# Two-layer trunk mixing gated convolution, pooling and dilated cached attention

A Trainium2 kernel in raw Bass, and a series of changes to it. Each change is traced through the code, then its result is given.

The kernel carries a transposed residual `xT` through `DEPTH` = 2 layers, with SP, PE, ACT and DVE each running its own instruction stream. PE, ACT and DVE walk the same static `SCHEDULE` inside a `Fori` over layers, while SP issues the weight and cache loads from an unrolled Python loop. PE writes PSUM: inside the layers, transposes go through `ptr`, projections through the three-deep ring `pj`, statistics through `ps`, and rotations and pooled products through `prt`. ACT evacuates banks, computes Exp and Ln and issues the small stores, and DVE does the remaining arithmetic. Order comes from cumulative semaphores: `upto` waits for `l * per[name] + n`, and paired `_full` and `_free` counts hand each PSUM buffer back and forth.

## The inputs

The reference program's inputs, by name, type and shape:

~~~text
x_prompt: float32 [1, 256, 1024]
x_sample: float32 [8, 1, 1024]
state_conv: float32 [2, 8, 30, 384]
state_pool: float32 [2, 8, 15, 256]
cache_k_win: float32 [2, 8, 2048, 6, 64]
cache_v_win: float32 [2, 8, 2048, 6, 64]
norm_g: float32 [2, 1024]
w_in: float32 [2, 1024, 3200]
conv_w: float32 [2, 31, 384]
conv_b: float32 [2, 384]
ln_g: float32 [2, 384]
ln_b: float32 [2, 384]
pool_w: float32 [2, 4, 64, 64]
pool_scale: float32 [2, 256]
q_norm_g: float32 [2, 64]
k_norm_g: float32 [2, 64]
w_out: float32 [2, 1024, 1024]
~~~

## The kernel

This version passes the check below. Parts that the changes do not touch are left out, as marked.

~~~python
from contextlib import ExitStack
import numpy as np
import concourse.bass as bass
from concourse import mybir
F32 = mybir.dt.float32
ALU = mybir.AluOpType
ACT = mybir.ActivationFunctionType
AX = mybir.AxisListType
P = 128
DEPTH, D_MODEL, SEQ, NS, PAST = 2, 1024, 256, 8, 2048
C_CONV, C_POOL, C_ATT, HD = 384, 256, 384, 64
NH = C_ATT // HD
CONV_W, POOL_BUF, POOL_WINDOWS = 31, 15, (2, 4, 8, 16)
DILATIONS, KEYS = (1, 4, 16), 128
EPS = 1e-6
D_IN = 3 * C_CONV + 2 * C_POOL + 4 * C_ATT
T = SEQ + NS
KD = D_MODEL // P
CT, PT_, AT = C_CONV // P, C_POOL // P, C_ATT // P
TAIL = CONV_W - 1
PER_S = P // NS
SCALE = float(HD) ** -0.5
MASKED = -1e30
GATHER = []
# ... lines 25 to 29 left out
SLOTS = sum(g[2] for g in GATHER)
NEW = SLOTS
SCORE_CUTS = [(0, 7), (7, 14), (14, SLOTS)]
COL = {}
# ... lines 34 to 38 left out
ROW_CW = 0
ROW_CB = CONV_W * CT
ROW_LG = ROW_CB + CT
ROW_LB = ROW_LG + CT
ROW_PS = ROW_LB + CT
ROW_NG = ROW_PS + PT_
ROW_QN = ROW_NG + KD
ROW_KN = ROW_QN + 1
ROWS = ROW_KN + 1
PROJ = [("q", t, "wq", t * P) for t in range(AT)]
# ... lines 49 to 56 left out
NPROJ = len(PROJ)
PIDX = {(g, t): n for n, (g, t, _, _) in enumerate(PROJ)}
RING = 3
NRING = NPROJ + KD
assert NRING % RING == 0
SCHEDULE = ["par", "st0", "st1", "rms"]
for _n in range(9):
# ... lines 64 to 66 left out
_side = {
    9: [("vtok", 0), "rep"],
    10: [("vtok", 1), ("score", 0)],
    11: ["qb", "kb"],
    12: [("soft", 0), "vb", ("score", 1)],
    13: [("probT", 0), ("ktok", 0), ("sscore", 0)],
    14: [("out", 0), ("soft", 1), ("score", 2), ("conv", 0, 6), ("sscore", 1)],
    15: [("probT", 1), ("ktok", 1), ("conv", 6, 12), "sconv"],
    16: [("out", 1), ("soft", 2), ("score", 3), ("conv", 12, 18), ("sscore", 2)],
    17: [("probT", 2), ("conv", 18, 27), "ssoft0"],
    18: [("out", 2), ("soft", 3), ("score", 4), ("conv", 27, 33), "ssoft1"],
    19: [("probT", 3), ("conv", 33, 42)],
    20: [("out", 3), ("soft", 4), ("score", 5), ("conv", 42, 51), "spv"],
    21: [("probT", 4), ("conv", 51, 60)],
    22: [("out", 4), ("soft", 5), ("conv", 60, 66), "pool"],
    23: [("probT", 5), ("conv", 66, 75)],
    24: [("out", 5), ("conv", 75, 84), "poolw", ("conv", 84, 93)],
}
for _n in range(9, NPROJ):
    SCHEDULE.append(("proj", _n))
    SCHEDULE += _side[_n]
SCHEDULE += ["tails", "ln"] + [("wout", m) for m in range(KD)]
TR = {}
for _s in SCHEDULE:
    if _s in ("par", "st0", "st1", "qb", "kb", "vb") or (isinstance(_s, tuple) and _s[0] in ("vtok", "ktok", "probT")):
        TR[_s] = len(TR)
    if _s == "tails":
        for _x in ("conv_p", "conv_s", "pool_ps"):
            TR[_x] = len(TR)
NTR = len(TR)
ST = {}
# ... lines 98 to 103 left out
NST = len(ST)
NRT = 2 * AT + PT_
PAIRS = DEPTH * NS
PAIRS_A, PAIRS_B, PAIRS_C = 2, 2, 2
PAIRS_IN = PAIRS_A + PAIRS_B + PAIRS_C
XROUNDS = 5
def multiplicity(off):
    return sum((off >= 0) & (off % d == 0) & (off <= d * KEYS) for d in DILATIONS)
def constants():
    f = np.float32
    half = HD // 2
# ... lines 115 to 122 left out
    for m in range(P):
        rot[m + half if m % HD < half else m - half, m] = -1.0 if m % HD < half else 1.0
    def log_of(c):
        return np.where(c > 0, np.log(np.maximum(c, 1)), MASKED).astype(f)
    i, j = part[:, None], np.arange(SEQ)[None, :]
# ... lines 128 to 144 left out
def trunk_program(nc, ins, const, const_at, outs):
    (y_prompt, y_sample, o_conv_p, o_pool_p, o_k_p, o_v_p, o_conv_s, o_pool_s, o_k_s, o_v_s) = outs
    with ExitStack() as ctx:
        def sb(name, shape):
            return ctx.enter_context(nc.sbuf_tensor(name, shape, F32))
        def bank(name):
            return ctx.enter_context(nc.psum_tensor(name, [P, 512], F32))
        def sem(name):
            return ctx.enter_context(nc.semaphore(name))
        cst = sb("cst", [P, const.shape[1]])
        C = {name: cst[:, a:b] for name, (a, b) in const_at.items()}
# ... lines 156 to 219 left out
        per = {}
        def counted(name, n):
            s = sem(name)
            per[name] = n
            return s, name
        S = {}
        for name, n in dict(
                par_in=10 * 16, st_in=2 * 16, pw_in=4 * 16, wq_q=16, wq_k=16, wq_v=16, wq_b=16, wq_c=16,
                wa_val=16, wa_glu=16, wa_gate=16, wo_0=16, wo_1=16, k_in=3 * NS * 16, v_in=3 * NS * 16,
                v_out=16, k_out=16, new_out=2 * 16, tail_out=4 * 16, state_out=2 * 16,
                pj_full=NRING, pj_free0=NRING // RING, pj_free1=NRING // RING, pj_free2=NRING // RING,
                tr_full=NTR, tr_free=NTR, st_full=NST, st_free=NST, rt_full=NRT, rt_free=NRT,
                sc_full=NH, sc_free=NH, o_full=NH, o_free=AT,
                xsq=1, r_h_ok=1, h_ok=1, qk_raw=2 * AT, qk_r=2 * AT, qk_ok=2 * AT,
                v_raw=AT, rep_ok=3, exp_ok=CT + AT + CT + PT_, u_ok=CT, sig_c_ok=AT, sig_a_ok=CT, sig_b_ok=PT_,
                nmax_ok=NH, p_raw=NH, p_ok=NH, ks_used=1, ssub=1, sexp=1, spm_ok=1, conv_ok=93, yc_ok=1,
                ysq=1, rstd_ok=1, z_ok=1, zexp=1, b_val_ok=PT_, pd_ok=1,
                mix_a=1, mix_b=PT_, mix_c=AT, mix_s=1, xT_ok=KD).items():
            S[name] = sem(name)
            per[name] = n
        const_in, x_in = sem("const_in"), sem("x_in")
        bulk_out, y_out = sem("bulk_out"), sem("y_out")
        zeroed, x_turned, x_copied = sem("zeroed"), sem("x_turned"), sem("x_copied")
        y_turned, y_copied = sem("y_turned"), sem("y_copied")
        dve_done = sem("dve_done")
        block = ctx.enter_context(nc.Block())
        def upto(eng, l, name, n):
            eng.wait_ge(S[name], l * per[name] + n)
        def last_layer(eng, l, name):
            if not isinstance(l, int) or l > 0:
                eng.wait_ge(S[name], l * per[name])
        def ring_free(eng, l, n):
            eng.wait_ge(S[f"pj_free{n % RING}"], l * (NRING // RING) + n // RING)
        cache = {"k": ins["cache_k_win"], "v": ins["cache_v_win"]}
        @block.sync
        def _(sp):
            sp.dma_start(x_tok[:, 0:2 * D_MODEL].rearrange("p (r d) -> p r d", r=2),
                         ins["x_prompt"].rearrange("b (r p) d -> p (b r) d", p=P)).then_inc(x_in, 16)
            sp.dma_start(x_tok[0:NS, 2 * D_MODEL:3 * D_MODEL],
                         ins["x_sample"].rearrange("s t d -> (s t) d")).then_inc(x_in, 16)
            sp.dma_start(cst[:, :], const).then_inc(const_in, 16)
            def bulk_pairs(first, count):
                n = (PAST - 1) * C_ATT
                with sp.Fori(0, count) as i:
                    for kind, out in (("k", o_k_s), ("v", o_v_s)):
                        src = cache[kind].rearrange("l s t h d -> (l s) (t h d)")[bass.ds(first + i, 1)]
                        dst = out.rearrange("l s t h d -> (l s) (t h d)")[bass.ds(first + i, 1)]
                        sp.dma_start(dst[:, 0:n].rearrange("o (c e f) -> (o c) e f", c=16, f=PAST - 1),
                                     src[:, C_ATT:].rearrange("o (c e f) -> (o c) e f", c=16, f=PAST - 1))\
                            .then_inc(bulk_out, 16)
            def one(name, l):
                return ins[name][bass.ds(l, 1)]
            def gather(kind, l, name):
                at = 0
                for lo, d, n in GATHER:
                    for s in range(NS):
                        rows = one(f"cache_{kind}_win", l)[:, s, lo:lo + d * n * PER_S]
                        rows = rows.rearrange("o (a b e) h d -> (o a) b e (h d)", a=PER_S, e=d)[:, :, 0, :]
                        sp.dma_start(kv[s * PER_S:(s + 1) * PER_S, at:at + n, :], rows).then_inc(S[name], 16)
                    at += n
            def weights(l, buf, at, w_name, c0, n, name):
                sp.dma_start(buf[:, :, at:at + n],
                             one(w_name, l)[:, :, c0:c0 + n].rearrange("o (k p) n -> p (o k) n", p=P))\
                    .then_inc(S[name], 16)
            for l in range(DEPTH):
                last_layer(sp, l, "tr_full")
                for r0, name, pat in ((ROW_CW, "conv_w", "o w (t c) -> (o w t) c"), (ROW_CB, "conv_b", "o (t c) -> (o t) c"),
                                      (ROW_LG, "ln_g", "o (t c) -> (o t) c"), (ROW_LB, "ln_b", "o (t c) -> (o t) c"),
                                      (ROW_PS, "pool_scale", "o (t c) -> (o t) c"), (ROW_NG, "norm_g", "o (t c) -> (o t) c")):
                    src = one(name, l).rearrange(pat, c=P)
                    sp.dma_start(prow[r0:r0 + src.shape[0], :], src).then_inc(S["par_in"], 16)
                for r0, name in ((ROW_QN, "q_norm_g"), (ROW_KN, "k_norm_g")):
                    for h in range(2):
# ... lines 293 to 308 left out
                weights(l, wa, C_CONV, "w_in", COL["a_glu"], C_CONV, "wa_glu")
                sp.wait_ge(x_copied, XROUNDS)
                last_layer(sp, l, "st_full")
                gather("k", l, "k_in")
# ... lines 313 to 318 left out
                upto(sp, l, "pj_full", 9)
                weights(l, wq, 2 * C_POOL, "w_in", COL["c_gate"], C_ATT, "wq_c")
                weights(l, wq, 0, "w_in", COL["b_val"], 2 * C_POOL, "wq_b")
                bulk_pairs(l * PAIRS_IN + PAIRS_A, PAIRS_B)
                upto(sp, l, "ks_used", 1)
                gather("v", l, "v_in")
                upto(sp, l, "pj_full", PIDX[("a_gate", CT - 1)] + 1)
                for h in range(2):
                    weights(l, wa, h * 512, "w_out", h * 512, 512, f"wo_{h}")
                bulk_pairs(l * PAIRS_IN + PAIRS_A + PAIRS_B, PAIRS_C)
            bulk_pairs(DEPTH * PAIRS_IN, PAIRS - DEPTH * PAIRS_IN)
            sp.wait_ge(bulk_out, 16 * 2 * PAIRS)
            for name in ("v_out", "k_out", "new_out", "tail_out", "state_out"):
                sp.wait_ge(S[name], DEPTH * per[name])
            sp.wait_ge(y_out, 32)
        @block.tensor
        def _(pe):
            def turn(out, in_, rows):
                return nc.tensor.transpose(out, in_, C["ident"][0:rows, 0:rows])
            pe.wait_ge(const_in, 16)
            pe.wait_ge(x_in, 32)
            for u in range(XROUNDS):
                if u >= 2:
                    pe.wait_ge(x_copied, u - 1)
                out = (psc, po)[u % 2]
                if u < 4:
# ... lines 345 to 348 left out
                else:
                    for k in range(KD):
                        col = 2 * D_MODEL + k * P
                        last = turn(out[:, k * NS:(k + 1) * NS], x_tok[0:NS, col:col + P], NS)
                last.then_inc(x_turned, 1)
            with pe.Fori(0, DEPTH) as l:
                def tr_use(step):
                    upto(pe, l, "tr_free", TR[step])
                for step in SCHEDULE:
                    kind = step[0] if isinstance(step, tuple) else step
                    if kind == "par":
                        upto(pe, l, "par_in", per["par_in"])
                        tr_use(step)
                        turn(ptr[:, 0:ROWS], prow[:, :], ROWS).then_inc(S["tr_full"], 1)
                    elif kind == "st0":
                        upto(pe, l, "st_in", per["st_in"])
# ... lines 365 to 396 left out
                    elif kind == "norm":
# ... lines 398 to 401 left out
                        upto(pe, l, "rt_free", i)
                        nc.tensor.matmul(prt[:, 0:T], C["rot"], qg[:, i % 2, :], start=True, stop=True).then_inc(S["rt_full"], 1)
                    elif kind in ("vtok", "ktok"):
                        j = step[1]
# ... lines 406 to 462 left out
                    elif kind == "poolw":
                        upto(pe, l, "pd_ok", 1)
                        upto(pe, l, "pw_in", per["pw_in"])
                        for t in range(PT_):
                            upto(pe, l, "rt_free", 2 * AT + t)
                            nc.tensor.matmul(prt[:, 0:T], pw[:, t, :], pd[:, t, :], start=True, stop=True)\
                                .then_inc(S["rt_full"], 1)
                    elif kind == "tails":
                        tr_use("conv_p")
# ... lines 472 to 483 left out
                    elif kind == "ln":
# ... lines 485 to 489 left out
                        upto(pe, l, "ysq", 1)
                        upto(pe, l, "st_free", ST["var"])
                        for t in range(CT):
                            last = nc.tensor.matmul(ps[:, 0:T], C["ones"], hT[:, t, :], start=(t == 0), stop=(t == CT - 1))
                        last.then_inc(S["st_full"], 1)
                    elif kind == "wout":
                        m = step[1]
                        n = NPROJ + m
                        if m == 0:
                            upto(pe, l, "mix_b", per["mix_b"])
                            upto(pe, l, "mix_c", per["mix_c"])
                            upto(pe, l, "mix_s", 1)
                            upto(pe, l, "mix_a", 1)
                        if m % 4 == 0:
                            upto(pe, l, f"wo_{m // 4}", 16)
                        ring_free(pe, l, n)
                        for k in range(KD):
                            last = nc.tensor.matmul(pj[n % RING][:, 0:T], wa[:, k, m * P:(m + 1) * P], mix[:, k, :],
                                                    start=(k == 0), stop=(k == KD - 1))
                        last.then_inc(S["pj_full"], 1)
            pe.wait_ge(S["xT_ok"], DEPTH * KD)
            for u in range(XROUNDS):
                if u >= 2:
                    pe.wait_ge(y_copied, u - 1)
                out = (psc, po)[u % 2]
                r, k0 = u // 2, 4 * (u % 2)
                if u < 4:
                    for k in range(4):
                        last = turn(out[:, k * P:(k + 1) * P], xT[:, k0 + k, r * P:(r + 1) * P], P)
                    last.then_inc(y_turned, 1)
                else:
                    for k in range(4):
                        turn(out[0:NS, k * P:(k + 1) * P], xT[:, k, SEQ:T], P)
                    for k in range(4):
                        last = turn(ptr[0:NS, k * P:(k + 1) * P], xT[:, 4 + k, SEQ:T], P)
                    last.then_inc(y_turned, 1)
        GATES = [(g, t) for g, t, _, _ in PROJ if g in ("a_glu", "c_gate", "a_gate", "b_gate")]
        GATE_SEM = {"a_glu": "u_ok", "c_gate": "sig_c_ok", "a_gate": "sig_a_ok", "b_gate": "sig_b_ok"}
        def wait_gate(eng, l, e):
            group, t = GATES[e]
            upto(eng, l, GATE_SEM[group], t + 1)
        @block.scalar
        def _(act):
            A = nc.scalar.activation
            nc.scalar.preload_act_table_set("natural_log_exp_and_others")
            act.wait_ge(const_in, 16)
            act.wait_ge(x_copied, XROUNDS)
            with act.Fori(0, DEPTH) as l:
                def tell(ins, name, n):
                    ins.then_inc(S[name], 1)
                    upto(act, l, name, n)
                def rsqrt_of(dst, src, scale, free_n, ok_sem, n):
                    tell(A(dst, src, ACT.Ln, scale=scale, bias=C["eps"]), "st_free", free_n)
                    tell(A(dst, dst, ACT.Exp, scale=-0.5), ok_sem, n)
                for step in SCHEDULE:
                    kind = step[0] if isinstance(step, tuple) else step
                    if kind == "st0":
                        upto(act, l, "tr_full", TR[step] + 1)
                        tell(nc.scalar.copy(u_smp[:, 0:2, :, 0:TAIL],
                                            ptr[:, 0:480].rearrange("p (t s w) -> p t s w", t=2, s=NS)), "tr_free", TR[step] + 1)
                    elif kind == "st1":
                        upto(act, l, "tr_full", TR[step] + 1)
                        nc.scalar.copy(u_smp[:, 2, :, 0:TAIL], ptr[:, 0:240].rearrange("p (s w) -> p s w", s=NS))
                        tell(nc.scalar.copy(p_smp[:, :, :, 0:POOL_BUF],
                                            ptr[:, 240:480].rearrange("p (t s w) -> p t s w", t=2, s=NS)), "tr_free", TR[step] + 1)
                    elif kind == "rms":
                        last_layer(act, l, "xT_ok")
                        tell(A(mix[:, :, :], xT[:, :, :], ACT.Square), "xsq", 1)
                        upto(act, l, "st_full", ST[step] + 1)
                        rsqrt_of(r_h[:, :], ps[:, 0:T], 1.0 / D_MODEL, ST[step] + 1, "r_h_ok", 1)
                    elif kind == "proj":
# ... lines 561 to 565 left out
                        if group in "qk":
# ... lines 567 to 571 left out
                            if i == 0:
                                upto(act, l, "tr_free", TR["par"] + 1)
                            tell(A(qg[:, i % 2, :], src, ACT.Copy, scale=gain), "qk_raw", i + 1)
                            act.sem_inc(free, 1)
                        elif group == "v":
                            tell(nc.scalar.copy(vT[:, t, :], src), "v_raw", t + 1)
                            act.sem_inc(free, 1)
                        elif group in ("a_glu", "c_gate", "a_gate", "b_gate"):
                            e = GATES.index((group, t))
                            if e >= 2:
                                wait_gate(act, l, e - 2)
                            tell(A(ex[:, e % 2, :], src, ACT.Exp, scale=-1.0), "exp_ok", e + 1)
                        elif group == "b_val":
                            nc.scalar.copy(p_ext[:, t, POOL_BUF:], src[:, 0:SEQ])
                            tell(nc.scalar.copy(p_smp[:, t, :, POOL_BUF], src[:, SEQ:T]), "b_val_ok", t + 1)
                            act.sem_inc(free, 1)
                    elif kind == "norm":
                        i = step[1]
                        upto(act, l, "st_full", ST[step] + 1)
                        rsqrt_of(r_qk[:, i % 2, :], ps[:, 0:T], 1.0 / HD, ST[step] + 1, "qk_r", i + 1)
                    elif kind in ("vtok", "ktok"):
                        j = step[1]
                        tok, out, name = (v_tok, o_v_p, "v_out") if kind == "vtok" else (k_tok, o_k_p, "k_out")
                        if j == 0:
                            last_layer(act, l, name)
                        upto(act, l, "tr_full", TR[step] + 1)
                        tell(nc.scalar.copy(tok[:, j, :], ptr[:, 0:C_ATT]), "tr_free", TR[step] + 1)
                        if j == 1:
                            act.dma_start(out[bass.ds(l, 1)].rearrange("l b (r p) h d -> p (l b r) (h d)", p=P),
                                          tok[:, :, :]).then_inc(S[name], 16)
                    elif kind == "rep":
                        upto(act, l, "qk_ok", 2 * AT)
                        for i, src in enumerate((qk[:, 0:AT], qk[:, AT:2 * AT], vT[:, :])):
                            tell(nc.scalar.copy(rep[:, i, :, :].rearrange("p t (s a) -> p t s a", s=NS),
                                                src[:, :, SEQ:T, None].to_broadcast([P, AT, NS, PER_S])), "rep_ok", i + 1)
                    elif kind in ("kb", "vb"):
                        j = 0 if kind == "kb" else 1
                        if kind == "kb":
                            last_layer(act, l, "new_out")
                        upto(act, l, "tr_full", TR[step] + 1)
                        tell(nc.scalar.copy(kvb[:, j, :], ptr[:, 0:C_ATT]), "tr_free", TR[step] + 1)
                        out = (o_k_s, o_v_s)[j]
                        act.dma_start(out[bass.ds(l, 1), :, PAST - 1].rearrange("l s h d -> (l s) (h d)"),
                                      kvb[0:P:PER_S, j, :]).then_inc(S["new_out"], 16)
                    elif kind == "soft":
                        h = step[1]
                        upto(act, l, "nmax_ok", h + 1)
                        A(sc[:, h % 2, 0:P], sc[:, h % 2, 0:P], ACT.Exp, bias=nmax[:, h % 2, 0:1],
                          accum_out=lsum[:, h % 2, 0:1])
                        tell(A(sc[:, h % 2, P:3 * P], sc[:, h % 2, P:3 * P], ACT.Exp, bias=nmax[:, h % 2, 1:2],
                               accum_out=lsum[:, h % 2, 1:2]), "p_raw", h + 1)
                    elif kind == "probT":
                        h = step[1]
                        if h >= 2:
                            upto(act, l, "o_full", h - 1)
                        upto(act, l, "tr_full", TR[step] + 1)
                        tell(nc.scalar.copy(pT[:, h % 2, :], ptr[:, 0:3 * P]), "tr_free", TR[step] + 1)
                    elif kind == "ssoft1":
                        upto(act, l, "ssub", 1)
                        tell(A(spr[:, :, :], ssc[:, :, :], ACT.Exp), "sexp", 1)
                    elif kind == "tails":
                        last_layer(act, l, "tail_out")
                        for name, copies in (("conv_p", ((t_conv_p, ptr[0:TAIL, 0:C_CONV], o_conv_p, "l b w c -> (l b w) c", None),)),
                                             ("conv_s", ((t_conv_s, ptr[0:NS, 0:C_CONV], o_conv_s, None, TAIL - 1),)),
                                             ("pool_ps", ((t_pool_p, ptr[0:POOL_BUF, 0:C_POOL], o_pool_p, "l b w c -> (l b w) c", None),
                                                          (t_pool_s, ptr[0:NS, C_POOL:2 * C_POOL], o_pool_s, None, POOL_BUF - 1)))):
                            upto(act, l, "tr_full", TR[name] + 1)
                            for dst, src, _, _, _ in copies:
                                last = nc.scalar.copy(dst[:, :], src)
                            tell(last, "tr_free", TR[name] + 1)
                            for dst, _, out, pat, row in copies:
                                o = out[bass.ds(l, 1)].rearrange(pat) if pat else \
                                    out[bass.ds(l, 1), :, row].rearrange("l s c -> (l s) c")
                                act.dma_start(o, dst[:, :]).then_inc(S["tail_out"], 16)
                    elif kind == "ln":
                        upto(act, l, "yc_ok", 1)
# ... lines 648 to 651 left out
                        upto(act, l, "z_ok", 1)
                        tell(A(hT[:, CT:2 * CT, :], yc[:, :, :], ACT.Exp, scale=-1.0), "zexp", 1)
            for u in range(XROUNDS):
                act.wait_ge(y_turned, u + 1)
                src = (psc, po)[u % 2]
                r, k0 = u // 2, 4 * (u % 2)
                if u < 4:
                    nc.scalar.copy(x_tok[:, r * D_MODEL + k0 * P:r * D_MODEL + (k0 + 4) * P], src[:, :]).then_inc(y_copied, 1)
                else:
                    nc.scalar.copy(x_tok[0:NS, 2 * D_MODEL:2 * D_MODEL + 512], src[0:NS, :])
                    nc.scalar.copy(x_tok[0:NS, 2 * D_MODEL + 512:3 * D_MODEL], ptr[0:NS, :]).then_inc(y_copied, 1)
            act.wait_ge(y_copied, XROUNDS)
            act.dma_start(y_prompt.rearrange("b (r p) d -> p (b r) d", p=P),
                          x_tok[:, 0:2 * D_MODEL].rearrange("p (r d) -> p r d", r=2)).then_inc(y_out, 16)
            act.dma_start(y_sample.rearrange("s t d -> (s t) d"), x_tok[0:NS, 2 * D_MODEL:3 * D_MODEL]).then_inc(y_out, 16)
        @block.vector
        def _(dve):
            V = nc.vector
# ... lines 670 to 673 left out
            dve.wait_ge(zeroed, 1)
            for u in range(XROUNDS):
                dve.wait_ge(x_turned, u + 1)
                src = (psc, po)[u % 2]
                if u < 4:
                    r, k0 = u // 2, 4 * (u % 2)
                    V.tensor_copy(xT[:, k0:k0 + 4, r * P:(r + 1) * P], src[:, :].rearrange("p (k c) -> p k c", k=4))\
                        .then_inc(x_copied, 1)
                else:
                    V.tensor_copy(xT[:, :, SEQ:T], src[:, 0:KD * NS].rearrange("p (k c) -> p k c", k=KD)).then_inc(x_copied, 1)
            dve.wait_ge(x_copied, XROUNDS)
            with dve.Fori(0, DEPTH) as l:
                chain = [0]
                def link(ins):
                    chain[0] += 1
                    ins.then_inc(dve_done, 1)
                    dve.wait_ge(dve_done, l * DVE_LINKS + chain[0])
                def tell(ins, name, n):
                    ins.then_inc(S[name], 1)
                    upto(dve, l, name, n)
                def gate(group, t, n, dst_sem):
                    e = GATES.index((group, t))
                    upto(dve, l, "exp_ok", e + 1)
                    link(V.tensor_scalar_add(ex[:, e % 2, :], ex[:, e % 2, :], 1.0))
                    link(V.reciprocal(ex[:, e % 2, :], ex[:, e % 2, :]))
                    return ex[:, e % 2, :]
                for step in SCHEDULE:
                    kind = step[0] if isinstance(step, tuple) else step
                    if kind == "par":
                        upto(dve, l, "tr_full", TR[step] + 1)
                        tell(V.tensor_copy(par[:, :], ptr[:, 0:ROWS]), "tr_free", TR[step] + 1)
                    elif kind == "rms":
                        upto(dve, l, "r_h_ok", 1)
                        for k in range(KD):
                            last = V.scalar_tensor_tensor(out=hT[:, k, :], in0=xT[:, k, :], scalar=par[:, ROW_NG + k:ROW_NG + k + 1],
                                                          in1=r_h[:, :], op0=ALU.mult, op1=ALU.mult)
# ... lines 710 to 817 left out
                    elif kind == "sconv":
                        for t in range(CT):
                            link(V.tensor_tensor(uw[:, :, :], u_smp[:, t, :, :], cw[:, t, None, :].to_broadcast([P, NS, CONV_W]), ALU.mult))
                            link(V.tensor_reduce(yc[:, t, SEQ:T], uw[:, :, :], AX.X, ALU.add))
                            link(V.tensor_scalar_add(yc[:, t, SEQ:T], yc[:, t, SEQ:T], par[:, ROW_CB + t:ROW_CB + t + 1]))
                    elif kind == "pool":
                        upto(dve, l, "b_val_ok", PT_)
                        L = POOL_BUF + SEQ
                        lo, hi = slice(0, 64), slice(64, P)
# ... lines 827 to 832 left out
                        link(V.tensor_tensor(pa[hi, 7:L], pb[hi, 7:L], pb[hi, 3:L - 4], ALU.add))
                        V.tensor_tensor(pd[hi, 1, 0:SEQ], pa[hi, 15:L], pa[hi, 7:L - 8], ALU.add)
                        for g, w in enumerate(POOL_WINDOWS):
                            part = slice(64 * (g % 2), 64 * (g % 2) + 64)
                            last = V.tensor_reduce(pd[part, g // 2, SEQ:T], p_smp[part, g // 2, :, 16 - w:16], AX.X, ALU.add)
                        link(last)
                        link(V.tensor_tensor(pd[:, :, :], pd[:, :, :], C["inv_cnt"].rearrange("p (t c) -> p t c", t=PT_), ALU.mult))
                        V.tensor_tensor(pd[:, :, 0:SEQ], pd[:, :, 0:SEQ], p_ext[:, :, POOL_BUF:], ALU.subtract)
                        tell(V.tensor_tensor(pd[:, :, SEQ:T], pd[:, :, SEQ:T], p_smp[:, :, :, POOL_BUF], ALU.subtract), "pd_ok", 1)
                    elif kind == "poolw":
                        for t in range(PT_):
                            upto(dve, l, "rt_full", 2 * AT + t + 1)
                            upto(dve, l, "sig_b_ok", t + 1)
                            tell(V.scalar_tensor_tensor(out=mix[:, CT + t, :], in0=prt[:, 0:T], scalar=par[:, ROW_PS + t:ROW_PS + t + 1],
                                                        in1=sig_b[:, t, :], op0=ALU.mult, op1=ALU.mult), "mix_b", t + 1)
                            dve.sem_inc(S["rt_free"], 1)
                    elif kind == "ln":
                        upto(dve, l, "st_full", ST["mean"] + 1)
                        upto(dve, l, "conv_ok", per["conv_ok"])
                        V.scalar_tensor_tensor(out=yc[:, :, :], in0=ps[:, None, 0:T].to_broadcast([P, CT, T]), scalar=-1.0 / C_CONV,
                                               in1=yc[:, :, :], op0=ALU.mult, op1=ALU.add).then_inc(S["yc_ok"], 1)
                        upto(dve, l, "yc_ok", 1)
                        dve.sem_inc(S["st_free"], 1)
                        upto(dve, l, "rstd_ok", 1)
                        link(V.tensor_tensor(yc[:, :, :], yc[:, :, :], r_h[:, None, :].to_broadcast([P, CT, T]), ALU.mult))
                        for t in range(CT):
                            last = V.tensor_scalar(yc[:, t, :], yc[:, t, :], par[:, ROW_LG + t:ROW_LG + t + 1],
                                                   par[:, ROW_LB + t:ROW_LB + t + 1], ALU.mult, ALU.add)
                        tell(last, "z_ok", 1)
                        link(V.tensor_tensor(sig_a[:, :, :], sig_a[:, :, :], yc[:, :, :], ALU.mult))
                        upto(dve, l, "zexp", 1)
                        z = hT[:, CT:2 * CT, :]
                        link(V.tensor_scalar_add(z, z, 1.0))
                        link(V.reciprocal(z, z))
                        tell(V.tensor_tensor(mix[:, 0:CT, :], sig_a[:, :, :], z, ALU.mult), "mix_a", 1)
                    elif kind == "wout":
                        m = step[1]
                        n = NPROJ + m
                        upto(dve, l, "pj_full", n + 1)
                        tell(V.tensor_tensor(xT[:, m, :], xT[:, m, :], pj[n % RING][:, 0:T], ALU.add), "xT_ok", m + 1)
                        dve.sem_inc(S[f"pj_free{n % RING}"], 1)
                assert chain[0] == DVE_LINKS, chain[0]
DVE_LINKS = 68
_INS = ["x_prompt", "x_sample", "state_conv", "state_pool", "cache_k_win", "cache_v_win", "norm_g", "w_in", "conv_w",
        "conv_b", "ln_g", "ln_b", "pool_w", "pool_scale", "q_norm_g", "k_norm_g", "w_out"]
_OUTS = [(1, SEQ, D_MODEL), (NS, 1, D_MODEL), (DEPTH, 1, TAIL, C_CONV), (DEPTH, 1, POOL_BUF, C_POOL),
         (DEPTH, 1, SEQ, NH, HD), (DEPTH, 1, SEQ, NH, HD), (DEPTH, NS, TAIL, C_CONV), (DEPTH, NS, POOL_BUF, C_POOL),
         (DEPTH, NS, PAST, NH, HD), (DEPTH, NS, PAST, NH, HD)]
def kernel(**inputs):
# ... lines 882 to 885 left out
    for name in _INS:
        a = np.ascontiguousarray(inputs[name])
        arrays[f"in_{name}"] = a
        ins[name] = nc.dram_tensor(f"in_{name}", a.shape, F32, kind="ExternalInput").ap()
    at, table = constants()
    arrays["in_const"] = table
    const = nc.dram_tensor("in_const", table.shape, F32, kind="ExternalInput").ap()
    outs = [nc.dram_tensor(f"out_{i}", s, F32, kind="ExternalOutput").ap() for i, s in enumerate(_OUTS)]
# ... lines 894 to 897 left out
~~~

## The check

Each version is built for the chip and then run in the instruction-level simulator with its race detector on. The run must end, and the outputs must be finite and agree with the reference within bounds. A version can fail by a data race (a PSUM bank conflict among them), a semaphore race, a deadlock, NaN or inf, wrong values, a read of memory that it has not written, or a refusal by the build. The simulator fills memory that was never written with NaN and refuses most reads of bytes that still belong to an earlier tile.

## Change 1, to the kernel above

This one passes the check and is taken as given; some later changes start from it.

~~~diff
--- before.py
+++ after.py
@@ -243,13 +243,19 @@
         y_turned, y_copied = sem("y_turned"), sem("y_copied")
         dve_done = sem("dve_done")
         block = ctx.enter_context(nc.Block())
+        START = ("pj_free0", "pj_free1", "pj_free2", "tr_free", "st_free", "rt_free", "sc_free", "o_free")
+        STAGED = {"v_staged": "v_out", "k_staged": "k_out", "new_staged": "new_out", "tail_staged": "tail_out"}
+        for name in STAGED:
+            S[name] = sem(name)
+            per[name] = 1
+        first = {name: 1 for name in (*START, *STAGED, "xT_ok")}
         def upto(eng, l, name, n):
-            eng.wait_ge(S[name], l * per[name] + n)
+            eng.wait_ge(S[name], l * per[name] + n + first.get(name, 0))
         def last_layer(eng, l, name):
             if not isinstance(l, int) or l > 0:
-                eng.wait_ge(S[name], l * per[name])
+                upto(eng, l, name, 0)
         def ring_free(eng, l, n):
-            eng.wait_ge(S[f"pj_free{n % RING}"], l * (NRING // RING) + n // RING)
+            upto(eng, l, f"pj_free{n % RING}", n // RING)
         cache = {"k": ins["cache_k_win"], "v": ins["cache_v_win"]}
         @block.sync
         def _(sp):
@@ -331,6 +337,14 @@
             for name in ("v_out", "k_out", "new_out", "tail_out", "state_out"):
                 sp.wait_ge(S[name], DEPTH * per[name])
             sp.wait_ge(y_out, 32)
+        @block.gpsimd
+        def _(pool):
+            for name in (*START, *STAGED):
+                pool.sem_inc(S[name], 1)
+            for l in range(DEPTH - 1):
+                for name, stored in STAGED.items():
+                    upto(pool, l, stored, per[stored])
+                    pool.sem_inc(S[name], 1)
         @block.tensor
         def _(pe):
             def turn(out, in_, rows):
@@ -507,7 +521,7 @@
                             last = nc.tensor.matmul(pj[n % RING][:, 0:T], wa[:, k, m * P:(m + 1) * P], mix[:, k, :],
                                                     start=(k == 0), stop=(k == KD - 1))
                         last.then_inc(S["pj_full"], 1)
-            pe.wait_ge(S["xT_ok"], DEPTH * KD)
+            upto(pe, DEPTH - 1, "xT_ok", KD)
             for u in range(XROUNDS):
                 if u >= 2:
                     pe.wait_ge(y_copied, u - 1)
@@ -533,7 +547,6 @@
             A = nc.scalar.activation
             nc.scalar.preload_act_table_set("natural_log_exp_and_others")
             act.wait_ge(const_in, 16)
-            act.wait_ge(x_copied, XROUNDS)
             with act.Fori(0, DEPTH) as l:
                 def tell(ins, name, n):
                     ins.then_inc(S[name], 1)
@@ -593,7 +606,7 @@
                         j = step[1]
                         tok, out, name = (v_tok, o_v_p, "v_out") if kind == "vtok" else (k_tok, o_k_p, "k_out")
                         if j == 0:
-                            last_layer(act, l, name)
+                            last_layer(act, l, name[0] + "_staged")
                         upto(act, l, "tr_full", TR[step] + 1)
                         tell(nc.scalar.copy(tok[:, j, :], ptr[:, 0:C_ATT]), "tr_free", TR[step] + 1)
                         if j == 1:
@@ -602,14 +615,15 @@
                     elif kind == "rep":
                         upto(act, l, "qk_ok", 2 * AT)
                         for i, src in enumerate((qk[:, 0:AT], qk[:, AT:2 * AT], vT[:, :])):
-                            tell(nc.scalar.copy(rep[:, i, :, :].rearrange("p t (s a) -> p t s a", s=NS),
-                                                src[:, :, SEQ:T, None].to_broadcast([P, AT, NS, PER_S])), "rep_ok", i + 1)
+                            nc.scalar.copy(rep[:, i, :, :].rearrange("p t (s a) -> p t s a", s=NS),
+                                           src[:, :, SEQ:T, None].to_broadcast([P, AT, NS, PER_S])).then_inc(S["rep_ok"], 1)
                     elif kind in ("kb", "vb"):
                         j = 0 if kind == "kb" else 1
                         if kind == "kb":
                             last_layer(act, l, "new_out")
                         upto(act, l, "tr_full", TR[step] + 1)
-                        tell(nc.scalar.copy(kvb[:, j, :], ptr[:, 0:C_ATT]), "tr_free", TR[step] + 1)
+                        nc.scalar.copy(kvb[:, j, :], ptr[:, 0:C_ATT]).then_inc(S["tr_free"], 1)
+                        upto(act, l, "tr_free", TR[step] + 1)
                         out = (o_k_s, o_v_s)[j]
                         act.dma_start(out[bass.ds(l, 1), :, PAST - 1].rearrange("l s h d -> (l s) (h d)"),
                                       kvb[0:P:PER_S, j, :]).then_inc(S["new_out"], 16)
@@ -618,8 +632,8 @@
                         upto(act, l, "nmax_ok", h + 1)
                         A(sc[:, h % 2, 0:P], sc[:, h % 2, 0:P], ACT.Exp, bias=nmax[:, h % 2, 0:1],
                           accum_out=lsum[:, h % 2, 0:1])
-                        tell(A(sc[:, h % 2, P:3 * P], sc[:, h % 2, P:3 * P], ACT.Exp, bias=nmax[:, h % 2, 1:2],
-                               accum_out=lsum[:, h % 2, 1:2]), "p_raw", h + 1)
+                        A(sc[:, h % 2, P:3 * P], sc[:, h % 2, P:3 * P], ACT.Exp, bias=nmax[:, h % 2, 1:2],
+                          accum_out=lsum[:, h % 2, 1:2]).then_inc(S["p_raw"], 1)
                     elif kind == "probT":
                         h = step[1]
                         if h >= 2:
@@ -630,7 +644,7 @@
                         upto(act, l, "ssub", 1)
                         tell(A(spr[:, :, :], ssc[:, :, :], ACT.Exp), "sexp", 1)
                     elif kind == "tails":
-                        last_layer(act, l, "tail_out")
+                        last_layer(act, l, "tail_staged")
                         for name, copies in (("conv_p", ((t_conv_p, ptr[0:TAIL, 0:C_CONV], o_conv_p, "l b w c -> (l b w) c", None),)),
                                              ("conv_s", ((t_conv_s, ptr[0:NS, 0:C_CONV], o_conv_s, None, TAIL - 1),)),
                                              ("pool_ps", ((t_pool_p, ptr[0:POOL_BUF, 0:C_POOL], o_pool_p, "l b w c -> (l b w) c", None),
@@ -682,6 +696,7 @@
                 else:
                     V.tensor_copy(xT[:, :, SEQ:T], src[:, 0:KD * NS].rearrange("p (k c) -> p k c", k=KD)).then_inc(x_copied, 1)
             dve.wait_ge(x_copied, XROUNDS)
+            dve.sem_inc(S["xT_ok"], 1)
             with dve.Fori(0, DEPTH) as l:
                 chain = [0]
                 def link(ins):
~~~

## Change 2, on top of change 1

~~~diff
--- before.py
+++ after.py
@@ -615,15 +615,14 @@
                     elif kind == "rep":
                         upto(act, l, "qk_ok", 2 * AT)
                         for i, src in enumerate((qk[:, 0:AT], qk[:, AT:2 * AT], vT[:, :])):
-                            nc.scalar.copy(rep[:, i, :, :].rearrange("p t (s a) -> p t s a", s=NS),
-                                           src[:, :, SEQ:T, None].to_broadcast([P, AT, NS, PER_S])).then_inc(S["rep_ok"], 1)
+                            tell(nc.scalar.copy(rep[:, i, :, :].rearrange("p t (s a) -> p t s a", s=NS),
+                                                src[:, :, SEQ:T, None].to_broadcast([P, AT, NS, PER_S])), "rep_ok", i + 1)
                     elif kind in ("kb", "vb"):
                         j = 0 if kind == "kb" else 1
                         if kind == "kb":
-                            last_layer(act, l, "new_out")
+                            last_layer(act, l, "new_staged")
                         upto(act, l, "tr_full", TR[step] + 1)
-                        nc.scalar.copy(kvb[:, j, :], ptr[:, 0:C_ATT]).then_inc(S["tr_free"], 1)
-                        upto(act, l, "tr_free", TR[step] + 1)
+                        tell(nc.scalar.copy(kvb[:, j, :], ptr[:, 0:C_ATT]), "tr_free", TR[step] + 1)
                         out = (o_k_s, o_v_s)[j]
                         act.dma_start(out[bass.ds(l, 1), :, PAST - 1].rearrange("l s h d -> (l s) (h d)"),
                                       kvb[0:P:PER_S, j, :]).then_inc(S["new_out"], 16)
@@ -632,8 +631,8 @@
                         upto(act, l, "nmax_ok", h + 1)
                         A(sc[:, h % 2, 0:P], sc[:, h % 2, 0:P], ACT.Exp, bias=nmax[:, h % 2, 0:1],
                           accum_out=lsum[:, h % 2, 0:1])
-                        A(sc[:, h % 2, P:3 * P], sc[:, h % 2, P:3 * P], ACT.Exp, bias=nmax[:, h % 2, 1:2],
-                          accum_out=lsum[:, h % 2, 1:2]).then_inc(S["p_raw"], 1)
+                        tell(A(sc[:, h % 2, P:3 * P], sc[:, h % 2, P:3 * P], ACT.Exp, bias=nmax[:, h % 2, 1:2],
+                               accum_out=lsum[:, h % 2, 1:2]), "p_raw", h + 1)
                     elif kind == "probT":
                         h = step[1]
                         if h >= 2:
~~~

The diff restores the ACT waits after the `rep` copies and the second `soft` activation, returns the `kvb` copy to `tell`, and gates `kb` on `new_staged` instead of `new_out`. Two things are to be checked: whether `new_staged` rises for a layer only after both `kvb` stores of the previous layer have landed, and whether the restored `tell` waits ask for counts that `rep_ok`, `tr_free` and `p_raw` reach.

`kb` and `vb` each store one half of `kvb` with `.then_inc(S["new_out"], 16)`, so a layer adds 32, which is `per["new_out"]`. Pool starts `new_staged` at 1; for l = 0 it runs `upto(pool, l, stored, per[stored])`, and since `new_out` is not in `first` this asks for 32 before the second increment. `kb` asks for 1 in layer 0 and 2 in layer 1. Layer 1's stores stand behind that gate, so 32 consists of both layer 0 stores at their full counts, which the Trainium skill's DMA page gives as the sign that data has landed. Pool awaits `v_out` and `k_out` first, and ACT issues both of those stores in layer 0, so no circle forms.

`tell` attaches one increment and then calls `upto` on ACT. The three `rep` copies bring `rep_ok` to 3l + 1, 3l + 2 and 3l + 3, the counts asked for. The second `soft` activation brings `p_raw` to 6l + h + 1, again the count asked for. For `kvb`, `tell` emits the same increment and the same `tr_free` wait that were written out before, ahead of the DMA.

Verdict: it passes the check.

Result: the version passed the check.

## Change 3, on top of change 1

~~~diff
--- before.py
+++ after.py
@@ -606,10 +606,11 @@
                         j = step[1]
                         tok, out, name = (v_tok, o_v_p, "v_out") if kind == "vtok" else (k_tok, o_k_p, "k_out")
                         if j == 0:
-                            last_layer(act, l, name[0] + "_staged")
+                            last_layer(act, l, name)
                         upto(act, l, "tr_full", TR[step] + 1)
-                        tell(nc.scalar.copy(tok[:, j, :], ptr[:, 0:C_ATT]), "tr_free", TR[step] + 1)
+                        nc.scalar.copy(tok[:, j, :], ptr[:, 0:C_ATT]).then_inc(S["tr_free"], 1)
                         if j == 1:
+                            upto(act, l, "tr_free", TR[step] + 1)
                             act.dma_start(out[bass.ds(l, 1)].rearrange("l b (r p) h d -> p (l b r) (h d)", p=P),
                                           tok[:, :, :]).then_inc(S[name], 16)
                     elif kind == "rep":
@@ -632,8 +633,8 @@
                         upto(act, l, "nmax_ok", h + 1)
                         A(sc[:, h % 2, 0:P], sc[:, h % 2, 0:P], ACT.Exp, bias=nmax[:, h % 2, 0:1],
                           accum_out=lsum[:, h % 2, 0:1])
-                        A(sc[:, h % 2, P:3 * P], sc[:, h % 2, P:3 * P], ACT.Exp, bias=nmax[:, h % 2, 1:2],
-                          accum_out=lsum[:, h % 2, 1:2]).then_inc(S["p_raw"], 1)
+                        tell(A(sc[:, h % 2, P:3 * P], sc[:, h % 2, P:3 * P], ACT.Exp, bias=nmax[:, h % 2, 1:2],
+                               accum_out=lsum[:, h % 2, 1:2]), "p_raw", h + 1)
                     elif kind == "probT":
                         h = step[1]
                         if h >= 2:
~~~

The diff gates `vtok` and `ktok` on `v_out` and `k_out` directly, waits on `tr_free` only before the `j == 1` store, and restores the ACT wait on `p_raw`. Two things are to be checked: whether that `tr_free` wait covers both copies into `tok` before the DMA reads them, and whether `last_layer` on `v_out` and `k_out` holds back overwrites until the previous layer's store has landed.

`tr_free` rises by one for each `ptr` step, on completion of the copy that carries the increment. Before the store ACT asks for `l * NTR + TR[step] + 1`, plus Pool's starting 1. That total is made of the starting increment, all steps of finished layers, and steps 0 through `TR[step]` of this one. The `j == 0` copy has a smaller `TR` number than the `j == 1` copy, so its increment is in the sum. A later free cannot stand in: PE refills the single `ptr` under `tr_use`, which demands all earlier frees. Both halves of `tok` are therefore written when `act.dma_start` is issued.

`v_out` and `k_out` each gain 16 per layer, from the one store at `j == 1`, and neither is in `first`. `last_layer` asks for 0 in layer 0 and 16 in layer 1. Layer 1's own store comes behind that wait, so the 16 is layer 0's complete store, and `tok` is free to overwrite.

The `p_raw` wait asks for 6l + h + 1, which the activation just issued supplies.

Verdict: it passes the check.

Result: the version passed the check.

## Change 4, to the kernel above

~~~diff
--- before.py
+++ after.py
@@ -533,7 +533,6 @@
             A = nc.scalar.activation
             nc.scalar.preload_act_table_set("natural_log_exp_and_others")
             act.wait_ge(const_in, 16)
-            act.wait_ge(x_copied, XROUNDS)
             with act.Fori(0, DEPTH) as l:
                 def tell(ins, name, n):
                     ins.then_inc(S[name], 1)
~~~

The diff removes ACT's wait for `x_copied` to reach `XROUNDS` before its layer loop. Two things are to be checked: whether ACT's first-layer `Square` of `xT` is ordered after all DVE copies into `xT` by the remaining `tr_full` and `tr_free` waits, and whether ACT's `st0` and `st1` copies, which come before it, depend on nothing that the removed wait ordered.

`SCHEDULE` begins `par`, `st0`, `st1`, `rms`, so `TR` numbers the first three 0, 1 and 2. ACT's `st0` copy ends in `tell`, which waits for `tr_free` to reach 2. ACT's own copy supplies one; the other is the increment on DVE's `par` copy, DVE's first free in the loop. That copy stands behind `dve.wait_ge(x_copied, XROUNDS)`, and each of the five copies into `xT` raises `x_copied` on completion. `st1` then asks for 3. ACT thus reaches `rms` after all five copies, although `last_layer(act, l, "xT_ok")` asks only for 0 in layer 0, and `Square` reads a complete `xT`.

The `st0` and `st1` copies read `ptr` and write `u_smp` and `p_smp`, each behind its own `tr_full` wait of 2 or 3. The DVE copies that the removed wait covered read `psc` and `po` and write `xT`, which are different buffers. PE's last input round also waits for `x_copied` at 3 before it turns `par`, and DVE's copies follow `dve.wait_ge(zeroed, 1)`, so ACT's `tr_full` wait lies behind `zeroed` as well.

Verdict: it passes the check.

Result: the version passed the check.

## Change 5, on top of change 2

~~~diff
--- before.py
+++ after.py
@@ -695,7 +695,6 @@
                 else:
                     V.tensor_copy(xT[:, :, SEQ:T], src[:, 0:KD * NS].rearrange("p (k c) -> p k c", k=KD)).then_inc(x_copied, 1)
             dve.wait_ge(x_copied, XROUNDS)
-            dve.sem_inc(S["xT_ok"], 1)
             with dve.Fori(0, DEPTH) as l:
                 chain = [0]
                 def link(ins):
~~~

The diff removes the DVE increment of `xT_ok` that follows its wait on `x_copied` and precedes its layer loop. Two things are to be checked: whether `xT_ok` still reaches every count that `upto` and `last_layer` request with the `first` offset, and whether ACT's first-layer `Square` is still ordered after the DVE copies into `xT`.

`first` still gives `xT_ok` an offset of 1, and `last_layer` calls `upto`. In layer 0 ACT's `rms` therefore waits for 0 * 8 + 0 + 1 = 1. With the DVE line gone, the increments of `xT_ok` come from DVE's `wout` steps, at the end of the layer. ACT parks before `Square`, so neither `xsq` nor the later `r_h_ok` is raised. DVE, in its own `rms`, runs `upto(dve, l, "r_h_ok", 1)` and parks there, ahead of every `wout`. ACT waits for DVE's `xT_ok`, DVE waits for ACT's `r_h_ok`, and both counts stay at 0.

The offset has two further shortfalls that come later: DVE's `tell` after the first `wout` would ask for 2 with 1 present, and PE's final wait asks for 8 + 8 + 1 = 17 where two layers supply 16. The `rms` wait is earlier in the schedule than both.

The order of `Square` after the copies is intact: ACT's `st0` waits for `tr_free` at 3, which includes DVE's `par` copy, itself behind `dve.wait_ge(x_copied, XROUNDS)`. The first layer stalls on the missing count alone.

Verdict: it deadlocks.

Result: the version deadlocked.

~~~text
DeadlockException: Deadlock detected!
simulate(): machine quiescent with 46 timeline(s) still parked — deadlock:
  core 0 I-1208: parked on SemWait { wait: SyncWait { sync_type: semaphore, id: 166, ant_name: Some("xT_ok"), wait_mode: sem_ge_reg, wait_value: None, wait_reg: Some("Activation_tmp_1205") }, receive_overhead_ns: 8 }
  core 0 I-1210: parked on DeviceAcquire { device: Engine { engine: Activation, component: WAIT_STAGE }, role: OTHER, parts: DeviceParts { mask: 65535, mode: 0 } }
  core 0 I-123: parked on SemWait { wait: SyncWait { sync_type: semaphore, id: 120, ant_name: Some("pj_full"), wait_mode: sem_ge_imm, wait_value: Some(9), wait_reg: None }, receive_overhead_ns: 0 }
[cut]
~~~
